# A change to a kernel

A Trainium2 kernel in raw Bass. Each change is traced through the code before it is run; then its result is given, and at the end why.

## The inputs

From the reference program:

~~~python
D_MODEL = 1024
BATCH = 1
SEQ = 1024
DEPTH = 1
DEC_BATCH = 8
DEC_SEQ = 4
PAST_LEN = 1024
PAGE_SIZE = 128
HEAD_DIM = 64
NSA_HEADS = 8
FOX_HEADS = 8
MIX_WIDTH = (NSA_HEADS + FOX_HEADS) * HEAD_DIM
NSA_KV_HEADS = 2
NSA_GROUP = NSA_HEADS // NSA_KV_HEADS
CMP_BLOCK = 32
CMP_STRIDE = 16
CMP_HIDDEN = 2 * HEAD_DIM
SLC_BLOCK = 64
N_SELECT = 16
WINDOW = 512
T5_BUCKETS = 32
T5_EXACT = T5_BUCKETS // 2
T5_MAX_DIST = 128
D_FF = -(-8 * D_MODEL // (3 * 256)) * 256
Q_BLOCK = 128
NORM_EPS = 1e-6
NEG_INF = -1e30
FORCE_SCORE = 1e4
FORGET_BIAS_INIT = 3.0
IN_SIZES = (NSA_HEADS * HEAD_DIM,) + (NSA_KV_HEADS * HEAD_DIM,) * 6 + (3 * NSA_HEADS,) + (FOX_HEADS * HEAD_DIM,) * 3 + (FOX_HEADS,)
IN_COLS = sum(IN_SIZES)
kernel_name = 'nsa_fox_hybrid_step'
_drawn_inputs = setup_inputs
def setup_inputs(seed: int = 0) -> dict:
    key = jax.random.key(seed)
    ks = jax.random.split(key, 32)
    def nrm(k, shape, scale=1.0):
        return scale * jax.random.normal(k, shape, jnp.float32)
    def gain(k, shape):
        return 1.0 + nrm(k, shape, 0.05)
    n_pages = PAST_LEN // PAGE_SIZE
    n_pool = (5 * DEC_BATCH * n_pages) // 4
    n_win = min(WINDOW, PAST_LEN)
    page_table = jax.random.permutation(ks[6], n_pool)[: DEC_BATCH * n_pages].reshape(DEC_BATCH, n_pages).astype(jnp.int32)
    return {
        'x_prompt': nrm(ks[0], (BATCH, SEQ, D_MODEL)),
        'x_sample': nrm(ks[1], (DEC_BATCH, DEC_SEQ, D_MODEL)),
        'cache_nsa_kv': nrm(ks[2], (DEPTH, n_pool, PAGE_SIZE, 4, NSA_KV_HEADS, HEAD_DIM)),
        'cache_fox_kv': nrm(ks[3], (DEPTH, n_pool, PAGE_SIZE, 2, FOX_HEADS, HEAD_DIM)),
        'cache_fox_logf': jax.nn.log_sigmoid(FORGET_BIAS_INIT + nrm(ks[4], (DEPTH, n_pool, PAGE_SIZE, FOX_HEADS))),
        'state_win_kv': nrm(ks[5], (DEPTH, DEC_BATCH, n_win, 2, NSA_KV_HEADS, HEAD_DIM)),
        'page_table': page_table,
        'rel_bias': nrm(ks[7], (T5_BUCKETS, NSA_HEADS), 0.5),
        'norm_mix_pre': gain(ks[8], (DEPTH, D_MODEL)),
        'norm_mix_post': gain(ks[9], (DEPTH, D_MODEL)),
        'norm_ffn_pre': gain(ks[10], (DEPTH, D_MODEL)),
        'norm_ffn_post': gain(ks[11], (DEPTH, D_MODEL)),
        'w_in': nrm(ks[12], (DEPTH, D_MODEL, IN_COLS), D_MODEL ** -0.5),
        'b_gate': nrm(ks[13], (DEPTH, 3, NSA_HEADS), 0.1),
        'b_forget': FORGET_BIAS_INIT + nrm(ks[14], (DEPTH, FOX_HEADS), 0.5),
        'cmp_pe': nrm(ks[15], (DEPTH, 2, CMP_BLOCK, HEAD_DIM), 0.1),
        'cmp_w1': nrm(ks[16], (DEPTH, 2, CMP_BLOCK * HEAD_DIM, CMP_HIDDEN), (CMP_BLOCK * HEAD_DIM) ** -0.5),
        'cmp_w2': nrm(ks[17], (DEPTH, 2, CMP_HIDDEN, HEAD_DIM), CMP_HIDDEN ** -0.5),
        'grp_norm_nsa': gain(ks[18], (DEPTH, NSA_HEADS * HEAD_DIM)),
        'grp_norm_fox': gain(ks[19], (DEPTH, FOX_HEADS * HEAD_DIM)),
        'w_o': nrm(ks[20], (DEPTH, MIX_WIDTH, D_MODEL), MIX_WIDTH ** -0.5),
        'w_ffn_gate': nrm(ks[21], (DEPTH, D_MODEL, D_FF), D_MODEL ** -0.5),
        'w_ffn_up': nrm(ks[22], (DEPTH, D_MODEL, D_FF), D_MODEL ** -0.5),
        'w_ffn_down': nrm(ks[23], (DEPTH, D_FF, D_MODEL), D_FF ** -0.5),
    }
def setup_inputs(seed=0):
    import zlib
    import numpy as np
    out = dict(_drawn_inputs(seed))
    spreads = {}
    factors = {}
    for name, (base, spread) in spreads.items():
        noise = np.random.default_rng([zlib.crc32(name.encode()), seed]).standard_normal(out[name].shape)
        drawn = base * np.exp(spread * noise) if base else spread * noise
        out[name] = jnp.asarray(drawn.astype(out[name].dtype))
    for name, factor in factors.items():
        out[name] = (out[name] * factor).astype(out[name].dtype)
    return out
~~~

## The kernel

This version passes the check below. Parts that the changes do not touch are left out, as marked.

~~~python
import numpy as np
import concourse.bass as bass
from concourse import mybir
from contextlib import ExitStack
F32 = mybir.dt.float32
F32R = mybir.dt.float32r
I32 = mybir.dt.int32
ACT = mybir.ActivationFunctionType
ALU = mybir.AluOpType
AX = mybir.AxisListType
P = 128
D = 1024
KD = D // P
T = 1024
QT = T // P
NS, TS = 8, 4
S = NS * TS
N = T + S
NB = N // 3
DH = 64
H = 8
# ... lines 22 to 24 left out
PAGES = PAST // PAGE
# ... lines 26 to 28 left out
CB, CS = 32, 16
# ... lines 30 to 36 left out
class Steps:
    def __init__(self, sem, names, rounds=1):
        self.sem, self.names, self.per = sem, list(names), len(names)
        self.index = {n: i for i, n in enumerate(self.names)}
        assert len(self.index) == self.per, "two steps of one name"
        self.slack = self.per if rounds > 1 else 0
        self.cursor = 0
    def start(self, eng):
        if self.slack:
            eng.sem_inc(self.sem, self.slack)
    def at(self, name, i=0, back=0):
        return i * self.per + (self.index[name] + 1 + self.slack - back * self.per)
    def wait(self, eng, name, i=0, back=0):
        if back and not self.slack:
            return
        eng.wait_ge(self.sem, self.at(name, i, back))
# ... lines 53 to 55 left out
        instruction.then_inc(self.sem, 1)
def apart(eng):
# ... lines 58 to 65 stand in the diff
        l.update(n0=n, t0=t, stored0=list(stored))
        n += 2 * l["pairs"]
        if l["turn"]:
            t += 2 * l["pairs"]
            per = [32, 48] if l["name"] == "win_kv" else [32, 32]
            l["per"] = per
            stored = [a + b * l["pairs"] for a, b in zip(stored, per)]
    return loops, n, t, stored
PLAN, NZ, NTURN, NAT_STORED = projection_plan()
TILE = {l["name"]: l["n0"] for l in PLAN}
KEY_TILES = [TILE["nsa_kv"] + 2, TILE["win_kv"]] + [TILE["fox_kv"] + k for k in range(H // 2)]
def program(nc, a, o, c):
# ... lines 78 to 80 left out
    with root:
        def sb(ctx, name, shape, dt=F32):
            return ctx.enter_context(nc.sbuf_tensor(name, shape, dt))
        def sem(name):
            return root.enter_context(nc.semaphore(name))
        psum = root.enter_context(nc.psum_tensor("psum", [P, 8, 512], F32))
        bank = [psum[:, i, :] for i in range(8)]
        zT = nc.dram_tensor("zT", (NZ, P, N), F32).ap()
        vw_nat = nc.dram_tensor("vw_nat", (T, P), F32).ap()
        negck = nc.dram_tensor("negck", (H, T), F32).ap()
        gfT = nc.dram_tensor("gfT", (GF, N), F32).ap()
        bias_tab = nc.dram_tensor("bias_tab", (H, P, 384), F32).ap()
        gates_dram = nc.dram_tensor("gates_dram", (3, NS, H * TS), F32).ap()
        kc_dram = nc.dram_tensor("kc_dram", (G * DH, NC), F32).ap()
        vc_dram = nc.dram_tensor("vc_dram", (NC, G * DH), F32).ap()
        x1_dram = nc.dram_tensor("x1_dram", (N, D), F32).ap()
        h_dram = nc.dram_tensor("h_dram", (FT, P, N), F32).ap()
        oT_dram = nc.dram_tensor("oT_dram", (2 * H * DH, N), F32).ap()
# ... lines 99 to 104 left out
        pages = sb(root, "pages", [1, NS * PAGES], I32)
        with ExitStack() as early:
            w1, chunks = early_tiles(nc, early)
# ... lines 108 to 127 left out
        w2_loaded, cleared = sem("b_w2_loaded"), sem("b_cleared")
        setup_loaded, new_loaded = sem("b_setup_loaded"), sem("b_new_loaded")
# ... lines 130 to 132 left out
        fox_loaded = [sem(f"c_fox_loaded{hp}") for hp in range(2)]
        shared_loaded = [sem(f"c_shared_loaded{n}") for n in range(2)]
# ... lines 135 to 143 stand in the diff
                ffn_out = sb(later, "ffn_out", [P, KD, N])
                x1 = sb(later, "x1", [P, QT, D])
# ... lines 146 to 149 left out
            w_o = [low[name][:, 0, e, :] for name in ("q_fox", "k_fox", "decay") for e in range(2)]
            w_o += [low["v_fox"][:, 0].rearrange("p t e d -> p (t e d)"), query_rows[:, 4 * T:5 * T]]
# ... lines 152 to 156 left out
def product(nc, dst, w_hi, w_lo, x_hi, x_lo, start, stop, onto=False):
    nc.tensor.matmul(dst, w_hi, x_hi, start=start, stop=False, skip_group_check=onto)
    nc.tensor.matmul(dst, w_hi, x_lo, start=False, stop=False, skip_group_check=onto)
# ... lines 160 to 165 stand in the diff
    return w1, ctx.enter_context(nc.sbuf_tensor("chunks", [P, 2, 2, PAGES, 2 * P], F32))
AHEAD = 46200
def ahead_tiles(nc, ctx):
    def sb(name, shape):
        return ctx.enter_context(nc.sbuf_tensor(name, shape, F32))
    sb("behind_ahead", [P, AHEAD])
    return dict(lf_rows=sb("lf_rows", [P, RN, PAGES, SEQ4, H]), q_nsa=sb("sq_nsa", [P, NS, 32]), q_fox=sb("sq_fox", [P, NS, 160]),
                k_new=sb("k_new", [P, 6, S]), lf_new=sb("lf_new", [32, RN, TS]), gates=sb("gates", [P, RN, 3]), iota=sb("iota", [P, 16]),
                bias_s=sb("bias_s", [P, P + TS]), mask_new=sb("mask_new", [P, TS + 2 * NEW]), overlap=sb("overlap", [NC, 16]),
                group_sum=sb("group_sum", [P, P]), neg_pick=sb("neg_pick", [32, SEQ4, 32]), w2k=sb("w2k", [P, 3 * DH]), w2v=sb("w2v", [P, DH]),
                pe_rows=sb("pe_rows", [CB, 2, G, DH]), ahead_end=sb("ahead_end", [P, 8]), bias_vec=sb("bias_vec", [H, 384]),
                rel=sb("rel", [33, H]), rel_rows=sb("rel_rows", [33, TS, P]), onehot=sb("onehot", [33, 384]))
def key_part_tiles(nc, ctx):
    ctx.enter_context(nc.sbuf_tensor("behind_key_parts", [P, AHEAD + 3240 + 384], F32))
    return [ctx.enter_context(nc.sbuf_tensor(name, [P, T], F32R)) for name in ("key_high", "key_low")]
def page_of(eng, pages, s, p):
    return eng.value_load(pages[0:1, s * PAGES + p:s * PAGES + p + 1], min_val=0, max_val=POOL_PAGES - 1)
def load_sequence(eng, a, pages, chunks, s, done):
    for p in range(PAGES):
        src = a["cache_nsa_kv"][0, bass.ds(page_of(eng, pages, s, p), 1)].rearrange("o p a g d -> (o p) (a g d)")[:, 0:2 * P]
        eng.dma_start(chunks[:, s // 2 % 2, s % 2, p, :], src).then_inc(done, 16)
def build_a(nc, a, o, c, env):
    (y_prompt, y_sample, nsa_kv_prompt, fox_kv_prompt, logf_prompt, win_kv_prompt,
     nsa_kv_sample, fox_kv_sample, logf_sample, win_kv_sample) = o
    ident, ones, gains, gf_nat, bank = (env[k] for k in ("ident", "ones", "gains", "gf_nat", "bank"))
    eps, pages, w1, chunks = (env[k] for k in ("eps", "pages", "w1", "chunks"))
    pages_loaded, w1_loaded, chunk_loaded = (env[k] for k in ("pages_loaded", "w1_loaded", "chunk_loaded"))
    zT, vw_nat, negck, gfT = (env[k] for k in ("zT", "vw_nat", "negck", "gfT"))
    lf_loaded, w2_loaded, cleared, setup_loaded, new_loaded = (env[k] for k in ("lf_loaded", "w2_loaded", "cleared", "setup_loaded", "new_loaded"))
    lf_rows, q_nsa, q_fox, k_new, lf_new, gates_s, bias_s = (env["ahead"][k] for k in ("lf_rows", "q_nsa", "q_fox", "k_new", "lf_new", "gates", "bias_s"))
    w2k, w2v, pe_rows, rel, rel_rows, onehot, bias_vec = (env["ahead"][k] for k in ("w2k", "w2v", "pe_rows", "rel", "rel_rows", "onehot", "bias_vec"))
    bias_tab, gates_dram = env["bias_tab"], env["gates_dram"]
    sem = env["sem"]
    ctx = ExitStack()
    with ctx:
        def sb(name, shape, dt=F32):
            return ctx.enter_context(nc.sbuf_tensor(name, shape, dt))
# ... lines 203 to 209 left out
        neg_cum = sb("neg_cum", [H, T])
        diag = sb("diag", [P, QT + 1, P])
        sb("x_rest", [P, (QT + 1) * D - 3 * N - T - (QT + 1) * P])
        with ExitStack() as first:
            w_gf = first.enter_context(nc.sbuf_tensor("w_gf", [P, KD, GF], F32))
            w_gf_hi = first.enter_context(nc.sbuf_tensor("w_gf_hi", [P, KD, GF], F32R))
            w_gf_lo = first.enter_context(nc.sbuf_tensor("w_gf_lo", [P, KD, GF], F32R))
        z_stage = sb("z_stage", [P, 2, N])
        with ExitStack() as first:
            square = first.enter_context(nc.sbuf_tensor("square", [P, D], F32))
# ... lines 220 to 224 left out
        w_ring = sb("w_ring", [P, 2, KD, P])
        w_hi = sb("w_hi", [P, 2, KD, P], F32R)
# ... lines 227 to 233 stand in the diff
        w_gf_loaded, gf_loaded = sem("w_gf_loaded"), sem("gf_loaded")
        ones_set = sem("ones_set")
# ... lines 236 to 241 left out
        rel_loaded, gates_stored, tab_stored = sem("rel_loaded"), sem("gates_stored"), sem("tab_stored")
        w_loaded = [sem(f"w_loaded{s}") for s in range(2)]
# ... lines 244 to 258 stand in the diff
                for p in range(half * PAGES // 2, (half + 1) * PAGES // 2):
                    for q in range(SEQ4):
                        page = page_of(sp, pages, r * SEQ4 + q, p)
# ... lines 262 to 266 left out
            sp.dma_start(pages[:, :], a["page_table"].rearrange("s (p o) -> o (s p)", o=1)).then_inc(pages_loaded, 16)
            for s in range(2):
                sp.sem_inc(zt_stored[s], 16)
                sp.sem_inc(nat_stored[s], 16)
            sp.wait_ge(head_act, GF_ACT + 4)
            sp.wait_ge(head_dve, GF_DVE + 8)
            sp.dma_start(gfT[:, :], gfz[:, :]).then_inc(gf_stored, 16)
            sp.dma_start(negck[:, :], neg_cum[:, :]).then_inc(gf_stored, 16)
            for l in PLAN:
                def pair(i):
                    for s in range(2):
                        n = i * 2 + (l["n0"] + s)
                        sp.wait_ge(z_copied, n + 3)
                        sp.dma_start(zT[bass.ds(n, 1)].rearrange("o p n -> p (o n)"), z_stage[:, s, :]).then_inc(zt_stored[s], 16)
                    if not l["turn"]:
                        return
                    for s in range(2):
                        m = i * 2 + (l["t0"] + s)
                        sp.wait_ge(turn_copied, m * 3 + 5)
                        done = nat_stored[s]
                        if l["name"] == "win_kv":
# ... lines 288 to 290 left out
                            sp.dma_start(win_kv_sample[0, :, WIN - TS:WIN, kv].rearrange("s t g d -> s t (g d)"),
# ... lines 292 to 294 left out
                        else:
                            op, os = (nsa_kv_prompt, nsa_kv_sample) if l["name"] == "nsa_kv" else (fox_kv_prompt, fox_kv_sample)
# ... lines 297 to 301 left out
                loop(sp, l["pairs"], pair)
                if l is PLAN[0]:
                    sp.wait_ge(head_dve, GF_COPIED + 2)
                    with nc.allow_non_contiguous_dma(reason="eight numbers per token"):
                        sp.dma_start(logf_prompt[0, 0].rearrange("(t p) h -> p t h", p=P), gf_nat[:, 0:QT, 0:H]).then_inc(gf_stored, 16)
                        sp.dma_start(logf_sample[0].rearrange("s t h -> (s t) h"), gf_nat[0:S, QT, 0:H]).then_inc(gf_stored, 16)
# ... lines 308 to 316 stand in the diff
            pool.memset(w_gf[:, :, :], 0.0).then_inc(ones_set, 1)
            pool.memset(gf_bias[:, :], 0.0).then_inc(ones_set, 1)
# ... lines 319 to 321 left out
            with nc.allow_non_contiguous_dma(reason="gains are one number per row"):
                pool.dma_start(gains[:, 0, :], a["norm_mix_pre"][0].rearrange("(k p) -> p k", p=P)).then_inc(mix_gain_loaded, 16)
                pool.wait_ge(ones_set, 5)
                pool.dma_start(w_gf[:, :, 0:H], W[:, :, 2840:2848]).then_inc(w_gf_loaded, 16)
# ... lines 326 to 328 left out
            with nc.allow_non_contiguous_dma(reason="gains are one number per row"):
# ... lines 330 to 333 left out
                pool.dma_start(gf_bias[0:H, :], a["b_forget"][0].rearrange("(h o) -> h o", o=1)).then_inc(gf_loaded, 16)
                pool.dma_start(gf_bias[GATE0:GATE0 + 24, :], a["b_gate"][0].rearrange("b (h o) -> (b h) o", o=1)).then_inc(gf_loaded, 16)
            pool.memset(rel[32:33, :], NEG).then_inc(cleared, 1)
            pool.wait_ge(cleared, 1)
            pool.memset(rel_rows[:, :, :], 0.0).then_inc(cleared, 1)
            pool.memset(q_nsa[:, :, :], 0.0).then_inc(cleared, 1)
            pool.memset(q_fox[:, :, :], 0.0).then_inc(cleared, 1)
            pool.memset(w2k[:, :], 0.0).then_inc(cleared, 1)
            def spread_bias():
                pool.wait_ge(cleared, 5)
                pool.wait_ge(rel_loaded, 32)
                for t in range(TS):
                    nc.gpsimd.tensor_copy(rel_rows[:, t, :].rearrange("p (q h t) -> p q h t", q=SEQ4, t=TS)[:, :, :, t],
                                          rel[:, :].unsqueeze(1).to_broadcast([33, SEQ4, H])).then_inc(cleared, 1)
            def load_sampled():
                with nc.allow_non_contiguous_dma(reason="gates, heads and forget logs of the sampled tokens"):
                    pool.wait_ge(gf_stored, 64)
                    for br in range(3):
                        pool.dma_start(gates_dram[br].rearrange("s (h t) -> h s t", t=TS),
                                       gfT[GATE0 + br * H:GATE0 + (br + 1) * H, T:N].rearrange("h (s t) -> h s t", t=TS)).then_inc(gates_stored, 16)
                    pool.wait_ge(head_dve, TAB_COPIED + 1)
                    pool.dma_start(bias_tab, bias_vec[:, :].unsqueeze(1).to_broadcast([H, P, 384])).then_inc(tab_stored, 16)
# ... lines 356 to 362 left out
                    for s in range(NS):
                        pool.dma_start(lf_new[s % SEQ4 * H:(s % SEQ4 + 1) * H, s // SEQ4, :], gfT[0:H, T + s * TS:T + (s + 1) * TS]).then_inc(new_loaded, 16)
# ... lines 365 to 369 left out
                    for s in range(2):
                        pool.wait_ge(zt_stored[s], stored)
                    pool.wait_ge(cleared, 5)
                    for h in range(H):
# ... lines 374 to 381 stand in the diff
                if l is PLAN[0]:
                    spread_bias()
                def pair(i):
                    for s in range(2):
                        n = i * 2 + (l["n0"] + s)
                        pool.wait_ge(w_split, n + 1)
                        pool.dma_start(w_ring[:, s], W[:, :, bass.ds(i * 256 + (l["col"] + s * P), P)]).then_inc(w_loaded[s], 16)
                loop(pool, l["pairs"], pair)
                if l is PLAN[0]:
                    pool.dma_start(win_kv_sample[0, :, 0:WIN - TS].rearrange("s w a g d -> s w (a g d)"),
                                   a["state_win_kv"][0, :, TS:WIN].rearrange("s w a g d -> s w (a g d)")).then_inc(win_moved, 16)
# ... lines 393 to 395 left out
        @block.tensor
# ... lines 397 to 496 left out
        def _(act):
# ... lines 498 to 526 left out
            act.wait_ge(head_dve, GF_DVE + 5)
            nc.scalar.activation(lf_abs[:, :], lf_abs[:, :], ACT.Exp, scale=-1.0).then_inc(head_act, 1)
            act.wait_ge(head_act, GF_ACT + 3)
# ... lines 530 to 543 stand in the diff
                    j = KEY_TILES.index(n)
                    act.wait_ge(z_copied, n + 3)
                    act.wait_ge(head_pe, TAB_DONE + 1)
                    if j:
                        act.wait_ge(key_stored, 64 * j)
                    nc.scalar.copy(key_high[:, :], z_stage[:, s, 0:T]).then_inc(key_high_set, 1)
                    act.wait_ge(key_high_set, j + 1)
                    for g in range(2):
                        act.dma_start(key_parts[j, g, 0:DH], key_high[g * DH:(g + 1) * DH, :].bitcast(F32)).then_inc(key_stored, 16)
                    act.wait_ge(key_low_set, j + 1)
                    for g in range(2):
                        act.dma_start(key_parts[j, g, DH:2 * DH], key_low[g * DH:(g + 1) * DH, :].bitcast(F32)).then_inc(key_stored, 16)
                def pair(i, keys=()):
                    for s in range(2):
# ... lines 558 to 560 left out
                        act.wait_ge(nat_stored[s], i * l["per"][s] + l["stored0"][s])
                        for part in range(3):
                            act.wait_ge(turned, m * 3 + (part + 1))
                            src = bank[6 + (part if s == 0 else 1 - part) % 2]
                            if part < 2:
                                nc.scalar.copy(nat[:, s, 4 * part:4 * part + 4, :],
                                               src[:, :].rearrange("p (q n) -> p q n", q=4)).then_inc(turn_copied, 1)
                            else:
                                nc.scalar.copy(nat[0:S, s, QT, :], src[0:S, 0:P]).then_inc(turn_copied, 1)
                        if s == 1 and s in keys:
# ... lines 571 to 576 stand in the diff
            by_k = gains[:, 0, :].unsqueeze(2)
            dve.sem_inc(w_split, 2)
# ... lines 579 to 605 left out
            dve.sem_inc(z_copied, 1)
# ... lines 607 to 610 left out
            nc.vector.tensor_copy(bias_vec[:, :], bank[7][0:H, 0:384]).then_inc(head_dve, 1)
            nc.vector.tensor_copy(bias_s[:, :], bank[6][:, 0:P + TS]).then_inc(head_dve, 1)
# ... lines 613 to 627 left out
            def forget_logs():
# ... lines 629 to 634 left out
                nc.vector.tensor_tensor(gfz[0:H, :], lf_min[:, :], lf_abs[:, :], ALU.subtract).then_inc(head_dve, 1)
                dve.wait_ge(head_dve, GF_DVE + 6)
                dve.wait_ge(ones_set, 5)
                nc.vector.tensor_tensor_scan(neg_cum[:, :], ones[0:H, 0:1].to_broadcast([H, T]), gfz[0:H, 0:T], 0.0, ALU.mult, ALU.subtract).then_inc(head_dve, 2)
            for l in PLAN:
                scale = SCALE if l["name"] in ("q_n", "q_f") else 1.0
                def take(i, s, ahead=True):
                    n = i * 2 + (l["n0"] + s)
                    dve.wait_ge(z_done, n + 3)
                    dve.wait_ge(zt_stored[s], i * 16 + 16 * (l["n0"] // 2 + 1))
# ... lines 645 to 648 left out
                    last.then_inc(z_copied, 1)
                    if ahead:
                        split(n + 2, s, i * 16 + 16 * (l["n0"] // 2 + 2))
                def key_low_of(n, s):
                    j = KEY_TILES.index(n)
                    dve.wait_ge(key_high_set, j + 1)
                    nc.vector.tensor_tensor(key_low[:, :], z_stage[:, s, 0:T], key_high[:, :].bitcast(F32), ALU.subtract).then_inc(key_low_set, 1)
# ... lines 656 to 668 left out
                    take(1, 1)
                else:
# ... lines 671 to 677 stand in the diff
        return
    with eng.Fori(0, count) as i:
        body(i)
SEQ4 = 4
RN = NS // SEQ4
NEW = SEQ4 * TS
L = PAST + TS
# ... lines 685 to 696 left out
        for c, (of, _, n) in enumerate(CT_TILES):
# ... lines 698 to 721 left out
B_JOBS = compress_jobs() + [job for r in range(RN) for job in key_jobs(r) + value_jobs(r)]
# ... lines 723 to 725 left out
        self.engine = {name: engine for name, engine, _ in jobs}
        self.bank, self.before = {}, {}
        for ring, banks in self.RINGS.items():
# ... lines 729 to 802 left out
def build_b(nc, a, o, c, env):
    (y_prompt, y_sample, nsa_kv_prompt, fox_kv_prompt, logf_prompt, win_kv_prompt,
     nsa_kv_sample, fox_kv_sample, logf_sample, win_kv_sample) = o
# ... lines 806 to 811 stand in the diff
    bias_s, mask_new, overlap, group_sum, neg_pick, w2k, w2v, pe_rows = (
        env["ahead"][k] for k in ("bias_s", "mask_new", "overlap", "group_sum", "neg_pick", "w2k", "w2v", "pe_rows"))
    ctx = ExitStack()
    with ctx:
        def sb(name, shape, dt=F32, where=None):
            return (where or ctx).enter_context(nc.sbuf_tensor(name, shape, dt))
        with ExitStack() as early:
            sb("early_space", [P, EARLY], where=early)
            chunksT = sb("chunksT", [P, 2, CS, 5, DH], where=early)
# ... lines 821 to 843 left out
        v_new = sb("v_new", [NEW, RN, 2 * P + 512])
# ... lines 845 to 850 left out
        B = Banks(B_JOBS)
# ... lines 852 to 869 left out
        block = env["block"]
        @block.sync
        def _(sp):
# ... lines 873 to 927 left out
            load_fox_queries(sp, env, 0, slice(0, T // 2), env["fox_rest_loaded"])
            load_bias(sp, env, slice(2, H), env["bias_rest_loaded"])
            load_shared_keys(sp, env, 1)
        @block.gpsimd
        def _(pool):
            ids = {}
            def read_four(r):
                ids.clear()
                for p in range(PAGES):
                    for q in range(SEQ4):
                        ids[p, q] = page_of(pool, pages, r * SEQ4 + q, p)
            def load_nsa(r):
                if r:
                    PE.wait(pool, ("o_nsa", r - 1))
                for q in range(SEQ4):
                    pool.dma_start(win_rows[:, :, q, :], a["state_win_kv"][0, r * SEQ4 + q].rearrange("(t p) a g d -> p t (a g d)", p=P)).then_inc(win_loaded, 16)
# ... lines 944 to 954 stand in the diff
                for q in range(SEQ4):
                    pool.dma_start(v_new[q * TS:(q + 1) * TS, r, P:2 * P],
                                   win_kv_sample[0, r * SEQ4 + q, WIN - TS:WIN, 1].rearrange("t g d -> t (g d)")).then_inc(v_new_loaded, 16)
                pool.dma_start(v_new[:, r, 2 * P:2 * P + 512], fox_kv_sample[0, four, :, 1].rearrange("s t h d -> (s t) (h d)")).then_inc(v_new_loaded, 16)
# ... lines 959 to 964 left out
            for r in range(RN):
                with nc.allow_non_contiguous_dma(reason="four tokens of four sequences per head"):
                    DVE.wait(pool, ("ev", ("ot_nsa", r)))
                    for g in range(G):
                        for q in range(SEQ4):
                            pool.dma_start(by_head[:, g * R:(g + 1) * R, T + r * 16 + q * TS:T + r * 16 + (q + 1) * TS],
                                           o_nsaT[g * DH:(g + 1) * DH, q * 32 + g * R * TS:q * 32 + (g + 1) * R * TS].rearrange("p (h t) -> p h t", t=TS)).then_inc(nsa_out_stored, 16)
# ... lines 972 to 977 left out
        @block.tensor
        def _(pe):
            def bank_of(job):
# ... lines 981 to 986 stand in the diff
            def rows_of(q):
# ... lines 988 to 993 stand in the diff
            def compress(st):
                tiles = [(t, count) for t, (of, _, count) in enumerate(CT_TILES) if of == st]
                for t, count in tiles:
                    pe.wait_ge(chunk_loaded[t % 2], CT_LOADED[t])
                    for kv in range(2):
                        for half in range(2 * count):
                            job = ("ct", t, kv, half)
                            dst = bank_of(job)
                            for k in range(4):
                                last = nc.tensor.transpose(dst[:, k * P:(k + 1) * P], chunks[:, t % 2, half // 2, half % 2 * 4 + k, kv * P:(kv + 1) * P], ident[:, :])
# ... lines 1004 to 1006 left out
                if st == 0:
                    pe.wait_ge(cleared, CLEARED + 1)
# ... lines 1009 to 1220 left out
        def evict_ct(eng, copy, steps, job):
# ... lines 1222 to 1224 left out
            if st:
                PE.wait(eng, ("hid", 0, 1, 1))
            steps.done(copy(chunksT[:, kv, :, first + half // 2, half % 2 * 32:half % 2 * 32 + 32].rearrange("p j c -> p c j"),
                            psum[:, B.bank[job], :].rearrange("p (c j) -> p c j", j=CS)), ("ev", job))
        def evict_keys(eng, copy, steps, job):
            kind, r, n = job[:3]
            PE.wait(eng, job)
            if kind == "kf":
                slot = (n * SEQ4 + job[3]) % 12
                if n >= 3:
                    PE.wait(eng, ("use_f", r, n - 3))
                elif r:
                    PE.wait(eng, ("use_f", r - 1, 7))
                dst = kT_fox[:, slot, :]
            elif kind == "kw":
                if n == 3:
                    PE.wait(eng, ("use_w", r, 0))
                elif r:
                    PE.wait(eng, ("use_s", r - 1, 7))
                dst = kT_nsa[:, n % 3, :]
            else:
                PE.wait(eng, ("use_s", r, n - 3) if n >= 3 else ("use_w", r, n + 1))
                dst = kT_nsa[:, (n + 1) % 3, :]
            steps.done(copy(dst, psum[:, B.bank[job], :]), ("ev", job))
        @block.scalar
        def _(act):
            def turn_done(job):
                _, r, _ = job
                PE.wait(act, job)
                src = psum[:, B.bank[job], :]
# ... lines 1255 to 1261 left out
                        last = nc.scalar.copy(ptT[:, PT[kind] + n:PT[kind] + n + full, :].rearrange("p k n -> p (k n)"), src[:, k * P:(k + full) * P])
                ACTS.done(last, ("ev", job))
# ... lines 1264 to 1269 stand in the diff
                        evict_ct(act, nc.scalar.copy, ACTS, job)
                for kv in range(2):
                    for g in range(G):
# ... lines 1273 to 1275 left out
                        if st == 0 and g == 0:
                            nc.scalar.copy(pe_bias[:, kv:kv + 1], psum[:, B.bank[job], n:n + 1]).then_inc(pe_copied, 1)
# ... lines 1278 to 1280 left out
                        ACTS.done(nc.scalar.activation(hidden[:, kv, g, 0:n], psum[:, B.bank[job], 0:n], ACT.Gelu_apprx_tanh, bias=pe_bias[:, kv:kv + 1]), ("ev", job))
# ... lines 1282 to 1309 left out
            with nc.allow_non_contiguous_dma(reason="four tokens of four sequences per head"):
                store_fox(act, RN - 1, env["fox_out_last"])
        @block.vector
        def _(dve):
            def bank(job):
                PE.wait(dve, job)
                return psum[:, B.bank[job], :]
# ... lines 1317 to 1319 left out
            def weigh(kind, r, s, at, br):
                ACTS.wait(dve, (f"exp_{kind}", r))
                f = stat[:, at + 8:at + 9]
                DVE.done(nc.vector.reciprocal(f, stat[:, at + 4:at + 5]), (f"rec_{kind}", r))
                DVE.wait(dve, (f"rec_{kind}", r))
                if br is not None:
# ... lines 1326 to 1331 stand in the diff
                        evict_ct(dve, nc.vector.tensor_copy, DVE, job)
                        if job[1:] == (0, 1, 3):
                            dve.wait_ge(pe_turned, 1)
                            dve.wait_ge(cleared, CLEARED + 1)
                            for kv in range(2):
                                last = nc.vector.tensor_copy(chunksT[:, kv, :, 4, 0:2], psum[:, 7, kv * CB:(kv + 1) * CB].rearrange("p (c j) -> p j c", c=2))
# ... lines 1338 to 1343 left out
            dve.wait_ge(new_loaded, 16 * NEW_LOADS)
            nc.vector.memset(bias_c[:, 0:55], 0.0).then_inc(bias_c_set, 1)
            nc.vector.tensor_copy(bias_c[:, 55:63], bias_s[:, 15:P:16]).then_inc(bias_c_set, 1)
            nc.vector.tensor_tensor(bias_new[:, :].rearrange("p (q t) -> p q t", t=TS), mask_new[:, TS + NEW:TS + 2 * NEW].rearrange("p (q t) -> p q t", t=TS),
                                    bias_s[:, P:P + TS].unsqueeze(1).to_broadcast([P, SEQ4, TS]), ALU.add).then_inc(bias_c_set, 1)
# ... lines 1349 to 1446 left out
KINDS = ("slc", "win", "fox")
# ... lines 1448 to 1496 left out
    first, before, holder, at = [], [], [None] * 4, 0
# ... lines 1498 to 1502 left out
        before.append(max([holder[b] for b in banks if holder[b] is not None], default=None))
# ... lines 1504 to 1563 left out
def query_tiles(nc, ctx):
    def sb(name, shape):
        return ctx.enter_context(nc.sbuf_tensor(name, shape, F32))
# ... lines 1567 to 1569 left out
    q_nsa, k_slc, k_win = [ctx.enter_context(nc.sbuf_tensor(name, [P, n, T], F32R)) for name, n in (("q_nsa", 4), ("k_slc", G), ("k_win", G))]
# ... lines 1571 to 1609 left out
def low_tiles(nc, ctx):
    def sb(name, shape, dt=F32):
        return ctx.enter_context(nc.sbuf_tensor(name, shape, dt))
    return dict(bias=sb("bias", [P, H, 2 * P]), causal=sb("causal", [P, P]), band=sb("band", [P, P]), decay=sb("decay", [P, 2, 2, T]),
                v_fox=sb("v_fox", [P, 2, QT, 2, DH]), q_fox=sb("q_fox", [P, 2, 2, T]), k_fox=sb("k_fox", [P, 2, 2, T]))
def low_parts(nc, ctx):
    ctx.enter_context(nc.sbuf_tensor("behind_parts", [P, H * 2 * P + 2 * P + 4 * T + 4 * QT * DH], F32))
    q_parts, k_parts = [ctx.enter_context(nc.sbuf_tensor(name, [P, 4, T], F32R))[:, :, :].rearrange("p (b e) t -> p b e t", e=2) for name in ("q_parts", "k_parts")]
    return dict(q_parts=q_parts, k_parts=k_parts, high_fox=ctx.enter_context(nc.sbuf_tensor("high_fox", [P, 2, P], F32R)))
C_END = 50944
def high_tile(nc, ctx):
    ctx.enter_context(nc.sbuf_tensor("behind_high", [P, C_END + 2 * QT * DH], F32))
    return ctx.enter_context(nc.sbuf_tensor("high_nsa", [P, 2, P], F32R))
def expanded_tiles(nc, ctx):
    ctx.enter_context(nc.sbuf_tensor("behind_expanded", [P, 3 * KD * N], F32))
    return ctx.enter_context(nc.sbuf_tensor("bias_cmp", [P, H, 120], F32)), ctx.enter_context(nc.sbuf_tensor("bias_cx", [P, 2, 2, 4, DH], F32))
# ... lines 1626 to 1631 left out
def last_tiles(nc, ctx):
    ctx.enter_context(nc.sbuf_tensor("behind_squares", [P, C_END], F32))
    return ctx.enter_context(nc.sbuf_tensor("squares", [P, 2, QT, DH], F32))
def build_c(nc, a, o, c, env, mixT, low, w_o, w_o_loaded, squares):
# ... lines 1636 to 1638 left out
    zT, vw_nat, negck, oT_dram, bias_tab, kc_dram, vc_dram = (env[k] for k in ("zT", "vw_nat", "negck", "oT_dram", "bias_tab", "kc_dram", "vc_dram"))
    sem = env["sem"]
# ... lines 1641 to 1645 left out
    q_fox, k_fox, high_fox, v_fox, decay, bias, causal, band = (low[k] for k in ("q_parts", "k_parts", "high_fox", "v_fox", "decay", "bias", "causal", "band"))
    high_nsa = env["high_nsa"]
    ctx = ExitStack()
    with ctx:
        def sb(name, shape, dt=F32):
            return ctx.enter_context(nc.sbuf_tensor(name, shape, dt))
# ... lines 1652 to 1668 left out
        ring = [psum[:, 4 + b, :] for b in range(3)]
# ... lines 1670 to 1703 left out
        block = env["block"]
# ... lines 1705 to 1723 left out
        def _(pe):
            pe.wait_ge(filled, 2)
            def scores(u):
# ... lines 1727 to 1752 left out
                of = "fox" if kind == "fox" else "nsa"
# ... lines 1754 to 1763 left out
            def turn(u):
# ... lines 1765 to 1768 left out
                        last = nc.tensor.transpose(place(("turn", g))[:, j * P:(j + 1) * P], probs[:, u % 4, (at + j) * P:(at + j + 1) * P], ident[:, :])
                    last.then_inc(turned, 1)
            def values(p):
# ... lines 1772 to 1790 left out
                col = (KINDS.index(kind) + 1) * P
# ... lines 1792 to 1989 left out
                nc.vector.tensor_copy(dst, place(("turn", g))[:, 0:n * P]).then_inc(copied["V"], 1)
# ... lines 1991 to 2093 left out
FFN_BASE = 20320
# ... lines 2095 to 2100 left out
def placed(nc, name, address, shape, dt=F32):
    with ExitStack() as ctx:
        ctx.enter_context(nc.sbuf_tensor("behind_" + name, [P, (address - FFN_BASE) // 4], F32))
        return ctx.enter_context(nc.sbuf_tensor(name, shape, dt))
# ... lines 2105 to 2241 left out
def build_d(nc, a, o, env, mixT, w_o, w_o_loaded, squares, hf_hi, hf_lo, tiles, x1, yT):
# ... lines 2243 to 2256 left out
    x1_dram, gains, psum, sem, ident, ones, eps = (env[k] for k in ("x1_dram", "gains", "psum", "sem", "ident", "ones", "eps"))
    ctx = ExitStack()
    with ctx:
        def sb(name, shape, dt=F32):
            return ctx.enter_context(nc.sbuf_tensor(name, shape, dt))
# ... lines 2262 to 2341 left out
        with nc.Block() as block:
# ... lines 2343 to 2412 left out
            def _(pe):
# ... lines 2414 to 2419 left out
                def turn(t):
# ... lines 2421 to 2517 left out
                for g in range(DOWN_GROUPS):
                    half, step = divmod(g, DOWN_STEPS)
                    EV.wait(pe, ("w_lo", g))
                    for q in range(FG):
# ... lines 2522 to 2526 left out
                        for c in range(2):
                            for b in range(3):
# ... lines 2529 to 2532 left out
                                tok, col = slice(b * NB, (b + 1) * NB), slice(c * P, (c + 1) * P)
# ... lines 2534 to 2835 left out
                        SV.done(nc.vector.tensor_tensor(weights(m, f"S{x}"), weights(m, one), weights(m, other), op), ("S", m, x))
# ... lines 2837 to 2969 left out
def constants():
# ... lines 2971 to 2983 left out
    head = row // TS
# ... lines 2985 to 2998 left out
~~~

## The check

Each version is built for the chip and then run in the instruction-level simulator with its race detector on. The run must end, and the outputs must be finite and agree with the reference within bounds. A version can fail by a data race, a semaphore race, a deadlock, NaN or inf, wrong values, a read of memory that it has not written, or a refusal by the build. The simulator fills memory that was never written with NaN and refuses most reads of bytes that still belong to an earlier tile.

## Change 1, to the kernel above

~~~diff
--- before.py
+++ after.py
@@ -58,8 +58,8 @@
     eng.nop(nofuse=True)
 def projection_plan():
     loops = [dict(name="q_n", col=0, pairs=2, turn=False), dict(name="nsa_kv", col=512, pairs=2, turn=True),
-             dict(name="win_kv", col=1024, pairs=1, turn=True), dict(name="q_f", col=1304, pairs=2, turn=False),
-             dict(name="fox_kv", col=1816, pairs=4, turn=True)]
+             dict(name="win_kv", col=1024, pairs=1, turn=True), dict(name="fox_kv", col=1816, pairs=4, turn=True),
+             dict(name="q_f", col=1304, pairs=2, turn=False)]
     n = t = 0
     stored = [16, 16]
     for l in loops:
@@ -135,9 +135,11 @@
         bias_rest_loaded, fox_rest_loaded = sem("c_bias_rest_loaded"), sem("c_fox_rest_loaded")
         chunk_loaded = [sem(f"chunk_loaded{n}") for n in range(2)]
         env = dict(locals())
-        build_a(nc, a, o, c, env)
         middle = root.enter_context(ExitStack())
         env["block"] = middle.enter_context(nc.Block())
+        env["z_copied"], env["turn_copied"], env["key_stored"] = sem("z_copied"), sem("turn_copied"), sem("key_stored")
+        env["zt_stored"], env["nat_stored"] = [sem(f"zt_stored{s}") for s in range(2)], [sem(f"nat_stored{s}") for s in range(2)]
+        build_a(nc, a, o, c, env)
         build_b(nc, a, o, c, env)
         with ExitStack() as ffn:
             with ExitStack() as later:
@@ -160,6 +162,10 @@
     return nc.tensor.matmul(dst, w_lo, x_hi, start=False, stop=stop, skip_group_check=onto)
 TURN_BANKS = (0, 1, 2, 6, 7)
 EARLY = KD * N + 2 * 2 * PAGES * 2 * P
+def projected(eng, env):
+    for s in range(2):
+        eng.wait_ge(env["zt_stored"][s], 16 + 16 * (NZ // 2))
+        eng.wait_ge(env["nat_stored"][s], NAT_STORED[s])
 def early_tiles(nc, ctx):
     w1 = ctx.enter_context(nc.sbuf_tensor("w1", [P, 2, CB, P], F32))
     ctx.enter_context(nc.sbuf_tensor("w1_rest", [P, KD * N - 2 * CB * P], F32))
@@ -227,7 +233,7 @@
         w_lo = sb("w_lo", [P, 2, KD, P], F32R)
         gf_bias = sb("gf_bias", [GF, 1])
         key_high, key_low = env["key_high"], env["key_low"]
-        key_high_set, key_low_set, key_stored = sem("key_high_set"), sem("key_low_set"), sem("key_stored")
+        key_high_set, key_low_set, key_stored = sem("key_high_set"), sem("key_low_set"), env["key_stored"]
         key_parts = env["key_parts"]
         x_loaded = [sem(f"x_loaded{t}") for t in range(QT + 1)]
         mix_gain_loaded, const_loaded, ident_loaded = sem("mix_gain_loaded"), sem("const_loaded"), sem("ident_loaded")
@@ -244,15 +250,12 @@
         w_high = sem("w_high")
         w_split = sem("w_split")
         z_done = sem("z_done")
-        z_copied = sem("z_copied")
-        zt_stored = [sem(f"zt_stored{s}") for s in range(2)]
+        z_copied, turn_copied, zt_stored, nat_stored = (env[k] for k in ("z_copied", "turn_copied", "zt_stored", "nat_stored"))
         turned = sem("turned")
-        turn_copied = sem("turn_copied")
-        nat_stored = [sem(f"nat_stored{s}") for s in range(2)]
         gf_stored = sem("gf_stored")
         win_moved = sem("win_moved")
         W = a["w_in"][0].rearrange("(k p) n -> p k n", p=P)
-        block = ctx.enter_context(nc.Block())
+        block = env["block"]
         @block.sync
         def _(sp):
             def load_lf(r, half):
@@ -308,9 +311,7 @@
                     sp.wait_ge(pages_loaded, 16)
                 if l is not PLAN[-1]:
                     load_lf(*LF_SEAM[l["name"]])
-            for s in range(2):
-                sp.wait_ge(zt_stored[s], 16 + 16 * (NZ // 2))
-                sp.wait_ge(nat_stored[s], NAT_STORED[s])
+            projected(sp, env)
             sp.wait_ge(gf_stored, 64)
         @block.gpsimd
         def _(pool):
@@ -374,8 +375,7 @@
                         g, p, e = h // R, h // 2, h % 2
                         pool.dma_start(q_nsa[g * DH:(g + 1) * DH, :, h * TS:(h + 1) * TS],
                                        zT[TILE["q_n"] + p, e * DH:(e + 1) * DH, T:N].rearrange("d (s t) -> d s t", t=TS)).then_inc(new_loaded, 16)
-                        pool.dma_start(q_fox[e * DH:(e + 1) * DH, :, p * 40 + e * TS:p * 40 + (e + 1) * TS],
-                                       zT[TILE["q_f"] + p, e * DH:(e + 1) * DH, T:N].rearrange("d (s t) -> d s t", t=TS)).then_inc(new_loaded, 16)
+                    pool.dma_start(k_new[:, 2:6, :], zT[TILE["fox_kv"]:TILE["fox_kv"] + 4, :, T:N].rearrange("n p t -> p n t")).then_inc(new_loaded, 16)
                     pool.dma_start(k_new[:, 0, :], zT[TILE["nsa_kv"] + 2, :, T:N]).then_inc(new_loaded, 16)
                     pool.dma_start(k_new[:, 1, :], zT[TILE["win_kv"], :, T:N]).then_inc(new_loaded, 16)
             for l in PLAN:
@@ -530,14 +530,12 @@
             nc.scalar.activation(lf_abs[:, :], lf_abs[:, :], ACT.Ln, bias=1.0).then_inc(head_act, 1)
             act.sem_inc(turn_copied, 2)
             for l in PLAN:
-                if l["name"] == "q_f":
-                    act.wait_ge(gf_stored, 64)
+                if l["name"] == "fox_kv":
                     for kv in range(2):
                         for half in range(2):
                             act.dma_start(w1[half * DH:(half + 1) * DH, kv], a["cmp_w1"][0, kv].rearrange("(t d) n -> d t n", d=DH)).then_inc(w1_loaded, 16)
+                    act.wait_ge(gf_stored, 64)
                     act.wait_ge(pages_loaded, 16)
-                    for b in range(4):
-                        load_sequence(act, a, pages, chunks, b, chunk_loaded[b // 2])
                 if not l["turn"]:
                     continue
                 def key_parts_of(n, s):
@@ -571,6 +569,8 @@
                             key_parts_of(i * 2 + l["n0"] + 1, s)
                 for i in range(l["pairs"]):
                     pair(i, [s for s in range(2) if l["n0"] + 2 * i + s in KEY_TILES])
+                    if l["name"] == "fox_kv":
+                        load_sequence(act, a, pages, chunks, i, chunk_loaded[i // 2])
             act.wait_ge(key_stored, 64 * len(KEY_TILES))
         @block.vector
         def _(dve):
@@ -671,7 +671,7 @@
                     for i in range(l["pairs"]):
                         n = l["n0"] + 2 * i
                         pair(i, ahead=n + 2 < NZ, keys=[s for s in range(2) if n + s in KEY_TILES])
-LF_SEAM = {"q_n": (0, 0), "nsa_kv": (0, 1), "win_kv": (1, 0), "q_f": (1, 1)}
+LF_SEAM = {"q_n": (0, 0), "nsa_kv": (0, 1), "win_kv": (1, 0), "fox_kv": (1, 1)}
 def loop(eng, count, body):
     if count == 1:
         body(0)
@@ -806,6 +806,7 @@
     ident, psum, sem, pages, w1, chunks = (env[k] for k in ("ident", "psum", "sem", "pages", "w1", "chunks"))
     pages_loaded, w1_loaded, chunk_loaded = (env[k] for k in ("pages_loaded", "w1_loaded", "chunk_loaded"))
     zT, oT_dram, kc_dram, vc_dram = (env[k] for k in ("zT", "oT_dram", "kc_dram", "vc_dram"))
+    z_copied, turn_copied = env["z_copied"], env["turn_copied"]
     lf_loaded, w2_loaded, cleared, setup_loaded, new_loaded = (env[k] for k in ("lf_loaded", "w2_loaded", "cleared", "setup_loaded", "new_loaded"))
     nsa_out_stored, fox_out_stored, filled, k_cmp, v_cmp = (env[k] for k in ("nsa_out_stored", "fox_out_stored", "filled", "k_cmp", "v_cmp"))
     lf_rows, q_nsa, q_fox, k_new, lf_new, gates, iota = (env["ahead"][k] for k in ("lf_rows", "q_nsa", "q_fox", "k_new", "lf_new", "gates", "iota"))
@@ -944,11 +945,18 @@
                 for p in range(PAGES):
                     for q in range(SEQ4):
                         pool.dma_start(nsa_page[:, p, q, :], a["cache_nsa_kv"][0, bass.ds(ids[p, q], 1)].rearrange("o p a g d -> (o p) (a g d)")[:, 2 * P:4 * P]).then_inc(nsa_loaded[p // 4], 16)
-            pool.memset(chunksT[:, :, :, 4, :], 0.0).then_inc(cleared, 1)
-            pool.dma_start(k_new[:, 2:6, :], zT[TILE["fox_kv"]:TILE["fox_kv"] + 4, :, T:N].rearrange("n p t -> p n t")).then_inc(new_loaded, 16)
             pool.wait_ge(pages_loaded, 16)
             read_four(0)
+            pool.wait_ge(z_copied, NZ + 2)
+            projected(pool, env)
+            pool.wait_ge(env["key_stored"], 64 * len(KEY_TILES))
+            pool.memset(chunksT[:, :, :, 4, :], 0.0).then_inc(cleared, 1)
             load_nsa(0)
+            with nc.allow_non_contiguous_dma(reason="four tokens of a head"):
+                for h in range(H):
+                    p, e = h // 2, h % 2
+                    pool.dma_start(q_fox[e * DH:(e + 1) * DH, :, p * 40 + e * TS:p * 40 + (e + 1) * TS],
+                                   zT[TILE["q_f"] + p, e * DH:(e + 1) * DH, T:N].rearrange("d (s t) -> d s t", t=TS)).then_inc(new_loaded, 16)
             for r in range(RN):
                 four = slice(r * SEQ4, (r + 1) * SEQ4)
                 pool.dma_start(v_new[:, r, 0:P], nsa_kv_sample[0, four, :, 3].rearrange("s t g d -> (s t) (g d)")).then_inc(v_new_loaded, 16)
@@ -981,6 +989,10 @@
                 before = B.before[job]
                 if before is not None:
                     ENG[B.engine[before]].wait(pe, ("ev", before))
+                else:
+                    pe.wait_ge(z_copied, NZ + 1 if B.bank[job] < 3 else NZ + 2)
+                    if B.bank[job] >= 6:
+                        pe.wait_ge(turn_copied, 2 + 3 * NTURN)
                 return psum[:, B.bank[job], :]
             def wait_ev(job):
                 ENG[B.engine[job]].wait(pe, ("ev", job))
@@ -988,6 +1000,7 @@
                 return slice(q * 32, (q + 1) * 32)
             def turn_positions():
                 pe.wait_ge(w2_loaded, 64)
+                pe.wait_ge(turn_copied, 2 + 3 * NTURN)
                 for kv in range(2):
                     last = nc.tensor.transpose(psum[:, 7, kv * CB:(kv + 1) * CB], pe_rows[:, kv].rearrange("t g d -> t (g d)"), ident[0:CB, 0:CB])
                 last.then_inc(pe_turned, 1)
@@ -1264,6 +1277,7 @@
             def exponent(kind, r, s, at):
                 DVE.wait(act, (f"max_{kind}", r))
                 ACTS.done(nc.scalar.activation(s[:, :], s[:, :], ACT.Exp, bias=stat[:, at:at + 1], scale=1.0, accum_out=stat[:, at + 4:at + 5]), (f"exp_{kind}", r))
+            projected(act, env)
             for st in range(2):
                 for job, engine, _ in compress_jobs():
                     if engine == "A" and job[0] == "ct" and CT_TILES[job[1]][0] == st:
@@ -1326,6 +1340,7 @@
                     DVE.done(nc.vector.tensor_tensor(f, f, gates[:, r, br:br + 1], ALU.mult), (f"fac_{kind}", r))
                     DVE.wait(dve, (f"fac_{kind}", r))
                 DVE.done(nc.vector.tensor_scalar(s[:, :], s[:, :], f, None, ALU.mult), (f"gate_{kind}", r))
+            projected(dve, env)
             for st in range(2):
                 for job, engine, _ in compress_jobs():
                     if engine == "V" and job[0] == "ct" and CT_TILES[job[1]][0] == st:
~~~

### Trace

1. Hunks in order.
- `projection_plan`: `fox_kv` moves before `q_f`; affects `n0`, `t0`, `stored0`, `TILE`, `KEY_TILES`.
- `program`: the `middle` block opens before `build_a`; `z_copied`, `turn_copied`, `key_stored`, `zt_stored`, `nat_stored` move into `env`.
- New `projected(eng, env)`: waits on the four store semaphores.
- `build_a`: takes those names and `env["block"]`, so the barrier between A and B disappears.
- sync tail: calls `projected(sp, env)`.
- gpsimd A: the eight `q_fox` loads leave, the `k_new[:, 2:6]` load enters.
- scalar A: `w1` loads before the `gf_stored` wait; `load_sequence` one per `fox_kv` pair.
- `LF_SEAM`: key renamed.
- gpsimd B: waits on `z_copied`, `projected`, `key_stored`, then the `chunksT` memset, `load_nsa(0)`, the `q_fox` loads.
- tensor B: waits in `bank_of` and `turn_positions`.
- scalar and vector B: `projected`.

2. Plan numbers. Pairs are 2, 2, 1, 4, 2, so NZ = 22. The tiles are q_n 0, nsa_kv 4, win_kv 8, fox_kv 10, q_f 18. NTURN = 14. `t0` is 0, 4, 6 as before, since `q_f` adds no turns. `stored` goes [16,16], [80,80], [112,128], then fox_kv adds 4 times [32,32], giving [240,256]. `KEY_TILES` = [6, 8, 10, 11, 12, 13], still rising, so `j` and the `64 * j` waits run in order. Column starts travel with each entry. Consumers shown index by `TILE[...]`. This closes.

3. Does `zt_stored` reach `projected`'s number? It begins at 16 and gets 16 for each of 11 pairs: 192 = 16 + 16 * 11. Each wait is the full total, so no partial DMA count satisfies it. The Trainium skill's DMA page says only the full increment means that data landed; full totals meet that.

4. Vector A at the new end. With `q_f` last, does `split` ask for tile 22? The visible `else` branch uses `ahead=n + 2 < NZ`: n = 18 gives true, n = 20 gives false. The other branch ends in `take(1, 1)`, and its condition is left out. The printed static branch bounds the final pair; no missing `w_loaded` is shown. The PE loops of A are also left out.

5. Banks. Tile n occupies three banks of 352 columns each. Tile 20 is slot 0, tile 21 slot 1. Stores wait `z_copied, n + 3`: tile 20 gives 23 = NZ + 1, tile 21 gives 24 = NZ + 2. `bank_of` with no predecessor waits 23 for banks 0 to 2 and 24 otherwise. Banks 6 and 7 are turn banks; the last tile m = 13 gives 13 * 3 + 5 = 44 = 2 + 3 * 14. `turn_positions`, which writes bank 7 directly, has the same wait. Could a first B transpose meet an A evacuation read? Those three lines order it after each one.

6. `w1` now goes before `gf_stored`. Could it overwrite a gfT or negck source? `early_tiles` pads `w1` with `w1_rest` to exactly KD*N = 8448 words, then places `chunks` of 8192 words. The A tiles named in the `x_rest` size (3N + T + 9P, inside 9216 words) include `neg_cum` and `diag`. The padding fits a leading KD*N tile followed by this group, putting `gfz` and `neg_cum` under `chunks`. The declarations in lines 203 to 209 are left out, so this is inferred from the sizes. `chunks` itself is still behind `act.wait_ge(gf_stored, 64)`.

7. `load_sequence` for i = 0..3 signals `chunk_loaded[i // 2]`: 0, 0, 1, 1, the same as the old loop. Slots `(s // 2 % 2, s % 2)` are four different ones. `pages_loaded` is awaited first. Could act block on `gf_stored` in a cycle? The logf stores come after sp's first loop and need `GF_COPIED + 2` from the head, not a fox_kv tile; no cycle appears.

8. Pool moves. `k_new[:, 2:6]` reads zT tiles 10 to 13. The wait before it is `pool.wait_ge(zt_stored[s], stored)`, whose value is in lines 365 to 369, left out. Formerly it had to cover q_f tiles below 14. Tiles 10 to 13 need 16 + 16 * 7 = 128. A value for everything before the last plan entry is now 160 and covers them; one based on the start of fox_kv would be 96 and would not. The printed code does not decide between them, so this remains a risk.

9. `q_fox` loads read zT tiles 18 to 21, after `projected(pool, env)` demands 192 on both slots. Their target was cleared by pool memsets, and `pool.wait_ge(cleared, 5)` stands ahead. `new_loaded` total: eight move out of A and into B, one moves into A; the total is unchanged and vector waits `16 * NEW_LOADS`. This closes.

10. SBUF overlay without a barrier. `chunksT` starts at word 16640, on A tiles. Last A accesses: `w_hi`, `w_lo` and the moving operands by PE for tile 21, which lead to `z_done`, `z_copied`, then `zt_stored` 192. `z_stage` transposes lead to `turned`, `turn_copied`, then `nat_stored`. `z_stage` DMA reads are `zt_stored` itself. Act and vector wait all of these in `projected`, pool as well, and sp before its B loads.

11. What of gf tiles for vector and act, which do not wait `gf_stored` in B? Act waited 64 before its chunk loads. The vector `ct` eviction waits PE, PE waits `chunk_loaded`, and those DMAs were issued after act's wait. The chain is complete. sp also waits `gf_stored` 64.

12. Key tiles. `key_stored` totals 64 * 6 = 384; act waits it at the end of A, pool before the memset. PE meets it through `pe.wait_ge(cleared, CLEARED + 1)`, which follows that memset. sp has no direct wait; its later shared-key loads follow B reuse waits in omitted lines. The key tiles begin at word 46200 + 3240 + 384 = 49824, above AHEAD, so the early B tiles would have to reach past the ahead area to touch them. No printed line does so.

13. The `win_kv_sample` and `nsa_kv_sample` reads into `v_new` need the sp stores of A. Those increment `nat_stored`, and `projected(pool, env)` waits 240 and 256. The reads follow it on the same queue. Ordered.

14. Deadlock over A and B on one queue: every new B wait is on a semaphore raised only by A work, which stands earlier on each engine. No A instruction needs a B one. Pool's `read_four(0)` keeps the same 32 values as before.

15. Weighing. No printed line gives a certain fault. The risks are the hidden `stored` value in step 8 and hidden A declarations. The riskiest new access is the B write over A tiles without a barrier, the `chunksT` memset and evictions, closed by `projected` together with `z_copied` and `key_stored`. The forecast is that the version passes.

Verdict before the run: it passes the check (chance of passing: 77 in 100).

### Result

The version passed the check. It also gave the right result on a Trainium2 chip.

## Why change 1 passed

A near version failed with a data race:

~~~text
RaceCondition: Single-core race (core 0)
WRITE(v_new) without proper synchronization with prior op READ(key_high) that updates key_stored to 336, but this WRITE only waited on key_stored >= 320. Both are SDMA packets (numbered per (queue, engine) ring, over the whole run, in the order their producers registered them): prior is packets on HWDGE queue of Activation (qActDynamicHW) engines 0,1,2,3,4,5,6,7,8,9,10,11,12,13,14,15 (#32 on engine 0); current is packets on SWDGE queue 0 (qPoolDynamic) engines 0,1,2,3,4,5,6,7,8,9,10,11,12,13,14,15 (#116 on engine 0): different DMA queues, and nothing but a waited semaphore orders packets acros [cut]
[cut]
~~~

From that version to this one:

~~~diff
--- before.py
+++ after.py
@@ -138,5 +138,5 @@
         middle = root.enter_context(ExitStack())
         env["block"] = middle.enter_context(nc.Block())
-        env["z_copied"], env["turn_copied"] = sem("z_copied"), sem("turn_copied")
+        env["z_copied"], env["turn_copied"], env["key_stored"] = sem("z_copied"), sem("turn_copied"), sem("key_stored")
         env["zt_stored"], env["nat_stored"] = [sem(f"zt_stored{s}") for s in range(2)], [sem(f"nat_stored{s}") for s in range(2)]
         build_a(nc, a, o, c, env)
@@ -234,5 +234,5 @@
         gf_bias = sb("gf_bias", [GF, 1])
         key_high, key_low = env["key_high"], env["key_low"]
-        key_high_set, key_low_set, key_stored = sem("key_high_set"), sem("key_low_set"), sem("key_stored")
+        key_high_set, key_low_set, key_stored = sem("key_high_set"), sem("key_low_set"), env["key_stored"]
         key_parts = env["key_parts"]
         x_loaded = [sem(f"x_loaded{t}") for t in range(QT + 1)]
@@ -950,4 +950,5 @@
             pool.wait_ge(z_copied, NZ + 2)
             projected(pool, env)
+            pool.wait_ge(env["key_stored"], 64 * len(KEY_TILES))
             pool.memset(chunksT[:, :, :, 4, :], 0.0).then_inc(cleared, 1)
             load_nsa(0)
~~~

With `build_a` and `build_b` now recording into one `env["block"]`, a B write into SBUF that A tiles used needs to be ordered by semaphore waits, direct or through another engine. The access that the near version left unordered is pool's DMA into `v_new`, whose bytes overlap `key_high`: the near version's message names this pair.

`act` stores each key tile with four DMAs of 16, two from `key_high` and two from `key_low`, so six tiles give 64 * 6 = 384. Before tile j, `act.wait_ge(key_stored, 64 * j)` reaches at most 64 * 5 = 320. The first `key_high` DMA of j = 5 raises the semaphore to 336, exactly the read in the message. The near version's pool had `z_copied` and `projected`, but neither covers `key_stored`. The checker credited it with 320 only, likely through `act`'s last such wait.

The passing version shares `key_stored` through `env` and adds `pool.wait_ge(env["key_stored"], 64 * len(KEY_TILES))` before the memset and all `v_new` loads. The rule comes from the message: different DMA queues are ordered by nothing but a waited semaphore. The Trainium skill's DMA page agrees, and adds that only the full count shows completion. Here 384 is the full total.

The trace in hindsight. The forecast was right. Step 12 decided it in part: it recounted 384 and noted that pool waits it before the memset, but not what the wait protects. False there: on early B tiles reaching the key tiles at word 49824, "No printed line does so". `v_new = sb("v_new", [NEW, RN, 2 * P + 512])` is such a tile; the message shows it overlapping `key_high`. Step 15 named the `chunksT` memset as riskiest; the near run failed at `v_new`. Step 8 rested on the left-out `stored` value; the pass shows no race at that read in the simulator, nor at step 6's `w1` loads. Steps 4 and 12 also leaned on omitted lines. The other counts hold: 192, 240 and 256, 44, 384.

To carry over. When the barrier between two phases is removed, list every DMA that still reads an old tile, and check that each other queue writing over those bytes knows, by its own wait or through another engine's wait, that this DMA is complete, as here by the DMA's own semaphore at its full total, and not just that the other stores are.
